# A change to a kernel

A Trainium2 kernel in raw Bass. Each change is traced through the code before it is run; then its result is given, and at the end why.

## The inputs

From the reference program:

~~~python
D_MODEL = 1024
BATCH = 1
SEQ = 256
DEPTH = 1
DEC_BATCH = 8
DEC_SEQ = 8
PAST_LEN = 1024
PAGE_SIZE = 128
H_A = 4
DK_A = 64
DV_A = 2 * DK_A
ROPE_THETA = 10000.0
Q_BLOCK = 128
H_M = 4
DH_M = 128
CONV_W = 4
M_CHUNK = 64
N_EXP = 32
TOP_K = 4
D_FF = D_MODEL
SWIGLU_LIMIT = 7.0
SWIGLU_ALPHA = 1.702
MOE_BLOCK = 128
EPS = 1e-6
W_QA = H_A * 2 * DK_A
W_VA = H_A * DV_A
W_M = H_M * DH_M
SPLIT_SIZES = (W_QA, W_QA, W_VA, W_M, W_M, W_M, W_M, 2 * H_M, D_MODEL, D_MODEL)
D_IN = sum(SPLIT_SIZES)
SPLIT_POINTS = tuple(sum(SPLIT_SIZES[: i + 1]) for i in range(len(SPLIT_SIZES) - 1))
kernel_name = "hybrid_diffattn_mlstm_moe_adaln_step"
F32 = jnp.float32
~~~

## The kernel

This version passes the check below. Parts that the changes do not touch are left out, as marked.

~~~python
from contextlib import ExitStack
import concourse.bass as bass
import numpy as np
from concourse import mybir
F32 = mybir.dt.float32
BF16 = mybir.dt.bfloat16
I32 = mybir.dt.int32
U32 = mybir.dt.uint32
ALU = mybir.AluOpType
ACT = mybir.ActivationFunctionType
AX = mybir.AxisListType.X
P = 128
D = 1024
KT = D // P
TP = 256
NB, TD = 8, 8
TS = NB * TD
NT = TP + TS
TILES = [(0, 128), (128, 128), (256, 64)]
H = 4
DK = 64
PAGES, PAGE = 8, 128
# ... lines 23 to 36 left out
SLOTS = 32
GROUPS = P // SLOTS
WIDE = FF // GROUPS
ROUNDS = -(-NT // SLOTS)
MAX_BLOCKS = NE + NT * TOPK // SLOTS
# ... lines 42 to 45 left out
AT_LATER = AT_BLOCKS + NE
AT_ROUND = AT_LATER + 1
AT_STEP = AT_ROUND + N_LIST
AT_ORDER = AT_STEP + N_LIST
N_INTS = AT_ORDER + NE
# ... lines 51 to 54 left out
        full = np.zeros((P, a.shape[1]), np.float32)
# ... lines 56 to 86 left out
        for j, (t0, m) in enumerate(TILES):
# ... lines 88 to 112 left out
def build(nc, I, O, const_at, n_const, n_keep, n_late):
    ctx = ExitStack()
    with ctx:
        def sb(name, shape, dt=F32):
            return ctx.enter_context(nc.sbuf_tensor(name, shape, dt))
        def sem(name):
            return ctx.enter_context(nc.semaphore(name))
        ring = sb("ring", [P, RING, UNIT])
        xT = sb("xT", [P, KT, NT])
        keep = sb("keep", [P, n_keep])
        vecT = sb("vecT", [P, 128])
# ... lines 124 to 133 left out
        ints = sb("ints", [1, N_INTS], I32)
        psum = ctx.enter_context(nc.psum_tensor("psum", [P, 8, 512], F32))
        def const(name, rows=P):
            a, m = const_at[name]
            if a + m <= n_keep:
                return keep[0:rows, a:a + m]
            if a >= n_late:
                return late_const[0:rows, a - n_late:a - n_late + m]
            return front_const[0:rows, a - n_keep:a - n_keep + m]
        class Area:
            def __init__(self, start):
                self.at = start
            def take(self, *shape):
                m = int(np.prod(shape))
                v = region[:, self.at:self.at + m]
                self.at += m
                assert self.at <= REGION, self.at
                if len(shape) == 2:
                    v = v.rearrange("p (a b) -> p a b", a=shape[0])
                if len(shape) == 3:
                    v = v.rearrange("p (a b c) -> p a b c", a=shape[0], b=shape[1])
                return v
        front_area = Area(0)
        front_const = front_area.take(n_late - n_keep)
        A = Area(front_area.at)
# ... lines 159 to 165 left out
        kTb = A.take(H, PAGES * PAGE)
# ... lines 167 to 212 left out
        tail_rows = raw_p.rearrange("p a b -> p (a b)")[:, 0:D]
# ... lines 214 to 216 left out
        cs_rows = cv.rearrange("p a b -> p (a b)")[:, 0:D]
        ada_rows = [tile.rearrange("p a b -> p (a b)")[:, 0:512] for tile in (hmT[:], h_rms, hr)]
        G = Area(front_area.at)
        sg = G.take(KT, NT)
        mT = G.take(KT, NT)
        E = Area(0)
        h2_tok = E.take(3, D)
        accT = E.take(KT, NT)
        fin_at = E.at
        bias_f32 = Area(E.at + KT * NT).take(2 * FF)
# ... lines 227 to 233 left out
        fin_junk = E.take(512)
# ... lines 235 to 237 left out
        E.at = max(E.at, fin_at + KT * NT + 2 * FF)
# ... lines 239 to 243 left out
        part_logits = fin_junk[:, 0:NT]
        split_rows = Area(E.at).take(2 * NT)
# ... lines 246 to 254 left out
        bd_rows = E.take(D)
        plan = E.take(2 + ROUNDS)
        begun = E.take(N_LIST)
        shift_logits = E.take(NE)
        active = E.take(N_LIST)
        least_row = E.take(NE)
        least8 = E.take(8)
        step_row = E.take(2 * NE + 1)
# ... lines 263 to 277 stand in the diff
        place_weight = spare[0:3 * NE, 0:2 * NT]
        weight_hot = spare[0:3 * NE, 2 * NT:2 * NT + P]
        split_f32 = split_rows[0:3 * NE, :]
        gu_bias = oT[:].rearrange("p h t -> p (h t)").bitcast(BF16)[0:3 * NE, 0:2 * FF]
        V_ADA, V_G1, V_G2, V_GF, V_WC, V_BC, V_GS, V_GM = 0, 48, 56, 64, 72, 104, 112, 113
        LAM, NLAM, COEF, GS = small[:, 0:4], small[:, 4:5], small[:, 5:6], small[:, 6:7]
        MX, LS, RC = small[:, 8:12], small[:, 12:16], small[:, 16:20]
# ... lines 285 to 287 left out
        EPS_COL = small[:, 48:49]
        pool_act = small[0:1, 49:50]
        BF = small[32:32 + H, 30:31]
        SC = small[:, 32:40]
# ... lines 292 to 389 left out
        weights_spread = sem("weights_spread")
        slot_found = sem("slot_found")
        selw_ready = sem("selw_ready")
        y_copied = sem("y_copied")
        combined = sem("combined")
# ... lines 395 to 403 stand in the diff
            k = turn.get(pool, 0)
            turn[pool] = k + 1
            b = pool[k % len(pool)]
            if used[b]:
                pe.wait_ge(bank_free[b], used[b])
            used[b] += 1
            groups[key] = (b, used[b])
            return psum[:, b, :]
        def bank(*key):
            return psum[:, groups[key][0], :]
        def full(*key):
            return bank_full[groups[key][0]], groups[key][1]
        def full_sem(*key):
            return bank_full[groups[key][0]]
        def drained(*key):
            return bank_free[groups[key][0]], groups[key][1]
        def free_sem(*key):
            return bank_free[groups[key][0]]
# ... lines 422 to 446 left out
        for i, (name, n_dma) in enumerate(units):
# ... lines 448 to 463 left out
        W_IN = I["w_in"]
        PIECE = {"q": 0, "k": 512, "v": 1024, "qm": 1536, "km": 2048, "vm": 2560, "om": 3072,
                 "ga0": 3592, "ga1": 4104, "gb0": 4616, "gb1": 5128}
        def unit_source(name):
            w, i = name[0], name[-1]
            if w == "ada":
                g = name[1]
                return I["w_ada"].rearrange("(k p) c -> p k c", p=P)[:, 2 * i:2 * i + 2,
# ... lines 472 to 474 left out
            if w in ("upa", "upb"):
                return I["w_up_a" if w == "upa" else "w_up_b"].rearrange("(k p) c -> p k c", p=P), 4
            if w in ("wo0", "wo1"):
                k = 4 * int(w[2])
                return I["w_out"].rearrange("(k p) c -> p k c", p=P)[:, k:k + 4, :], 4
            assert w == "C"
            return I["state_C"].rearrange("b h d e -> d (b h) e"), 32
        def load_pages(engine, name):
            cache = I["cache_k" if name[0] == "K" else "cache_v"]
            dst = unit(name, PAGES)
            for g in range(PAGES):
                at = PAGES * name[1] + g
# ... lines 487 to 493 stand in the diff
        def _(pe):
            def mm(out, lhsT, rhs, start, stop):
                return pe.matmul(out, lhsT, rhs, start=start, stop=stop, skip_group_check=True)
            ident = const("ident")
            ones = const("causal")[:, P:2 * P]
# ... lines 499 to 502 left out
            for k in range(KT):
                last = pe.transpose(out[:, 9 * k:9 * k + 9], c_rows[0:9, P * k:P * k + P], ident[0:9, 0:9])
            last.then_inc(full_sem("cT"), 1)
            pe.wait_ge(x_in, 48)
            for j, (t0, n) in enumerate(TILES):
                for half in range(2):
                    out = claim(pe, ALLB, "xT", j, half)
                    for i in range(4):
                        k = 4 * half + i
                        last = pe.transpose(out[:, P * i:P * i + n], x_tok[0:n, j, P * k:P * k + P],
                                            ident[0:n, 0:n])
                    last.then_inc(full_sem("xT", j, half), 1)
            CHUNK = [slice(32 * c, 32 * c + 32) for c in range(4)]
            def ada_first(half, rows):
                key = ("ada", 0, half)
                if rows == 0:
                    claim(pe, (6,), *key)
                out = bank(*key)
                name = ("ada", 0, 2 * half + rows)
                pe.wait_ge(*landed(name))
                w = unit(name, 4)
                for j in range(4):
                    k = 4 * rows + j
# ... lines 526 to 528 left out
                if rows == 0:
# ... lines 530 to 535 left out
            def turn_ada_first(half):
                pe.wait_ge(*drained("ada", 0, half))
                out = claim(pe, (7,), "adaT", 0, half)
                for q in range(2):
                    last = pe.transpose(out[:, P * q:P * q + P],
                                        ada_rows[0][:, 256 * half + P * q:256 * half + P * q + P], ident)
                last.then_inc(full_sem("adaT", 0, half), 1)
            def ada(g, rows):
                if rows[0] == 0:
                    claim(pe, ALLB, "ada", g)
                out = bank("ada", g)
                for i in rows:
# ... lines 548 to 562 left out
            def turn_ada(g):
                pe.wait_ge(*drained("ada", g))
                out = claim(pe, ALLB, "adaT", g)
                for q in range(4):
                    last = pe.transpose(out[:, P * q:P * q + P], ada_rows[g][:, P * q:P * q + P], ident)
# ... lines 568 to 571 left out
            pe.transpose(out[:, 0:117], vec_rows[0:117, :], ident[0:117, 0:117]).then_inc(full_sem("vec"), 1)
# ... lines 573 to 618 left out
            def turn_heads(name, j):
# ... lines 620 to 623 left out
                for h in range(H):
                    last = pe.transpose(out[:, P * h:P * h + n], src[0:n, P * h:P * h + P], ident[0:n, 0:n])
# ... lines 626 to 646 left out
                       kT[DK * c:DK * c + DK, h, 0:P * (qb + 1)], True, True).then_inc(full_sem("S", i, c), 1)
# ... lines 648 to 682 left out
            for i, (h, qb) in enumerate(items):
# ... lines 684 to 688 left out
                for t in range(qb + 1):
                    last = pe.transpose(out[:, P * t:P * t + P], s_pair[:, i % 2, 0, P * t:P * t + P], ident)
                last.then_inc(full_sem("aT", i), 1)
                if i:
                    att_values(i - 1)
            att_values(len(items) - 1)
            def turn_keys(b, pages=range(PAGES)):
# ... lines 696 to 702 stand in the diff
                if pages[-1] == PAGES - 1:
                    last_use[("K", b)] = full("kTb", b, PAGES - 1)
            HEAD = [slice(32 * h, 32 * h + 32) for h in range(H)]
            def dec_scores(b):
                for half in range(2):
                    out = claim(pe, (4 + half,), "Sd", b, half)
                    for g in range(4 * half, 4 * half + 4):
                        pe.wait_ge(*drained("kTb", b, g))
                    for h in range(H):
                        last = mm(out[HEAD[h], :], q_blocks[:, b, HEAD[h]],
                                  kTb[:, h, 512 * half:512 * half + 512], True, True)
                    last.then_inc(full_sem("Sd", b, half), 1)
                out = claim(pe, (2,), "Sn", b)
                for h in range(H):
                    last = mm(out[HEAD[h], 0:TS], q_blocks[:, b, HEAD[h]], kT[:, h, TP:NT], True, True)
# ... lines 718 to 722 left out
            for b in range(NB):
                pe.wait_ge(dec_exp, b + 1)
                for half in range(2):
                    out = claim(pe, (6 + half,), "pT", b, half)
                    for i in range(4):
                        g = 4 * half + i
                        last = pe.transpose(out[:, P * i:P * i + P], p_dec[:, P * g:P * g + P], ident)
                    last.then_inc(full_sem("pT", b, half), 1)
                out = claim(pe, (3,), "pTn", b)
                pe.transpose(out[0:TS, 0:P], p_dec[:, PAGES * PAGE:PAGES * PAGE + TS], ident)\
# ... lines 733 to 745 left out
                for h in range(H):
                    last = mm(out[HEAD[h], 0:P], pTn[0:TS, HEAD[h]], va[0:TS, 2, P * h:P * h + P],
# ... lines 748 to 754 left out
                pe.transpose(out[:, 0:P], o_rows, ident).then_inc(full_sem("odT", b), 1)
            pe.wait_ge(o_squared, 1)
            for h in range(H):
                out = claim(pe, LOW, "oss", h)
                mm(out[:, 0:NT], ones, o_sq[:, h, :], True, True).then_inc(full_sem("oss", h), 1)
# ... lines 760 to 791 left out
            pe.transpose(out[:, 192:224], n_rows[0:32, :], ident[0:32, 0:32]).then_inc(full_sem("cs"), 1)
# ... lines 793 to 813 left out
            c0 = unit(("C", 0), 32)
            for j in range(3):
                pe.wait_ge(*drained("vm", j))
            for h in range(H):
# ... lines 818 to 826 left out
                mm(out[0:TS, 384:448], ck[:, TP:NT], cq[:, TP:NT], True, True).then_inc(full_sem("st", h), 1)
# ... lines 828 to 849 left out
                for half in range(2):
                    out = claim(pe, ALLB, "Cs", h, half)
                    rows = slice(32 * half, 32 * half + 32)
# ... lines 853 to 872 left out
                mm(out[:, TP:NT], ones, qe, False, True).then_inc(full_sem("den", h), 1)
# ... lines 874 to 877 left out
                mm(out[:, 0:NT], ones, hsq, True, True).then_inc(full_sem("hss", h), 1)
# ... lines 879 to 881 left out
            pe.transpose(out[0:36, 0:P], nT, ident).then_inc(full_sem("n_out"), 1)
# ... lines 883 to 911 left out
            mm(ss2[:, 0:NT], ones, x1_sq[:, KT - 1, :], False, True).then_inc(full_sem("ss2"), 1)
# ... lines 913 to 920 left out
            for j, (t0, n) in enumerate(TILES):
                rows = out[0:n, NE * j:NE * j + NE]
# ... lines 923 to 1013 left out
            mm(out[:, 2 * NE:3 * NE], ones, mask[:, 1, :], False, True)
            for i in range(3):
                mm(out[0:NE, 128:129], mask[:, i, :], ones[:, 0:1], i == 0, i == 2)
            for i in range(3):
                last = mm(out[0:1, 160:160 + NE], ones[:, 0:1], mask[:, i, :], i == 0, i == 2)
# ... lines 1019 to 1028 left out
            mm(out[0:NE, 0:NE], ones[0:1, 0:NE], step_row[0:1, 0:NE], True, True)
            mm(out[0:NE, NE:NE + 1], step_row[0:1, 0:NE], ones[0:1, 0:1], True, True)\
# ... lines 1031 to 1035 left out
            mm(out[0:1, 2 * NE:3 * NE], const("number", NE), reached[0:NE, 2, :], True, True)\
# ... lines 1037 to 1043 left out
            mm(out[0:1, 0:N_LIST], ones[0:NE, 0:1], begun[0:NE, :], True, True)
            mm(out[0:1, P:P + N_LIST], plan[0:NE, 0:1], begun[0:NE, :], True, True)
            mm(out[0:1, 2 * P:2 * P + N_LIST], const("number", NE), active[0:NE, :], True, True)\
# ... lines 1047 to 1049 left out
            for name, rows in (("wT", wts), ("placeT", eq)):
                out = claim(pe, SIDE, name)
                for j, (t0, n) in enumerate(TILES):
                    for g in range(3):
                        last = mm(out[NE * g:NE * g + NE, t0:t0 + n], rows[0:n, j, :], ident[0:n, 0:n], True, True)
# ... lines 1055 to 1067 left out
            later = pe.value_load(ints[0:1, AT_LATER:AT_LATER + 1], min_val=NE - 1, max_val=MAX_BLOCKS - 1)
            expert_now, expert_last = pe.alloc_register("expert_now"), pe.alloc_register("expert_last")
            pe.reg_mov(expert_last, 0)
            pe.reg_mov(expert_now, pe.value_load(ints[0:1, AT_STEP + 1:AT_STEP + 2], min_val=0, max_val=NE - 1))
            with pe.Fori(0, later) as p:
                expert_block(p + 1, nc.snap(expert_now, min_val=0, max_val=NE - 1),
                             nc.snap(expert_last, min_val=0, max_val=NE - 1),
                             lambda: pe.value_load(ints[0:1, bass.ds(p + (AT_STEP + 2), 1)], min_val=0, max_val=NE))
            blocks = later + 1
# ... lines 1077 to 1081 left out
            down_half(0, NE - 1, False)
            pe.wait_ge(y_copied, blocks)
            pe.wait_ge(selw_ready, blocks)
            combine(0)
            pe.wait_ge(gate_clamped, blocks)
# ... lines 1087 to 1112 stand in the diff
            return s, own_count[s.name]
        def over(ap, axis, n):
            v = ap.unsqueeze(axis)
            shape = list(v.shape)
            shape[axis] = n
            return v.to_broadcast(shape)
        @block.vector
        def _(dve):
# ... lines 1121 to 1125 left out
            iota, valid = const("iota"), const("valid")
            ident = const("ident")
            step(dve.memset(M0[:, 0:1], 0.0))
            step(dve.memset(tok_rstd, 1.0))
            dve.memset(EPS_COL, EPS).then_inc(eps_set, 1)
# ... lines 1131 to 1146 left out
            for j, (t0, n) in enumerate(TILES):
                dve.wait_ge(*full("xT", j, 0))
                src = bank("xT", j, 0).rearrange("p (k t) -> p k t", k=4)[:, :, 0:n]
                dve.tensor_copy(xT[:, 0:4, t0:t0 + n], src).then_inc(free_sem("xT", j, 0), 1)
            for j in range(3):
                for half in range(2):
                    dve.wait_ge(*drained("xT", j, half))
            dve.wait_ge(root1, 1)
            step(dve.reciprocal(tok_rstd, tok_rstd))
            for j, (t0, n) in enumerate(TILES):
                last = dve.tensor_scalar(rstd_diag[0:n, t0:t0 + n], ident[0:n, 0:n], tok_rstd[0:n, j:j + 1], None,
# ... lines 1158 to 1160 left out
            for half in range(2):
                at = slice(4 * half, 4 * half + 4)
                last = dve.tensor_tensor(hT[:, at, :], xT[:, at, :], over(bank("rstd1")[:, 0:NT], 1, 4), ALU.mult)
            last.then_inc(free_sem("rstd1"), 1)
            dve.wait_ge(*drained("rstd1"))
            def ada_bias(g):
                dve.wait_ge(*full("adaT", g))
                turned = bank("adaT", g).rearrange("p (q c r) -> p c q r", q=4, c=4)[:, :, :, 0:9]
                bias = vecT[:, V_ADA + 16 * g:V_ADA + 16 * g + 16].rearrange("p (c q) -> p c q", c=4)
                dve.tensor_tensor(modT[:, 16 * g:16 * g + 16, :].rearrange("p (c q) r -> p c q r", c=4), turned,
                                  over(bias, 3, 9), ALU.add)\
                    .then_inc(free_sem("adaT", g), 1)
                dve.wait_ge(*drained("adaT", g))
            def ada_bias_first(half):
                dve.wait_ge(*full("adaT", 0, half))
                for s in range(2):
                    turned = bank("adaT", 0, half).rearrange("p (q s c r) -> p s c q r", q=4, s=2, c=2)[
                        :, s, :, 0:2, 0:9]
                    at = 8 * s + 4 * half
                    bias = vecT[:, V_ADA + at:V_ADA + at + 4].rearrange("p (c q) -> p c q", c=2)
                    last = dve.tensor_tensor(modT[:, at:at + 4, :].rearrange("p (c q) r -> p c q r", c=2), turned,
                                             over(bias, 3, 9), ALU.add)
# ... lines 1183 to 1197 left out
            dve.tensor_copy(vecT[:, 0:117], bank("vec")[:, 0:117]).then_inc(free_sem("vec"), 1)
# ... lines 1199 to 1223 left out
            for w in "qk":
                for j, (t0, n) in enumerate(TILES):
# ... lines 1226 to 1239 left out
                    for part in range(1 if j < 2 else 2):
                        rows = slice(n * part, n * part + n)
# ... lines 1242 to 1249 left out
            for h in range(H):
                for c in range(2):
                    rows = slice(DK * c, DK * c + DK)
# ... lines 1253 to 1265 left out
                    dve.tensor_tensor(s_pair[:, i % 2, c, 0:n], bank("S", i, c)[:, 0:n], am[:, 256 - n:256],
                                      ALU.add).then_inc(free_sem("S", i, c), 1)
# ... lines 1268 to 1288 left out
            def key_pages(b):
                if b:
                    dve.wait_ge(*full("Sn", b - 1))
                for g in KEY_PAGES["dve"]:
                    dve.wait_ge(*full("kTb", b, g))
                    dve.tensor_copy(kTb[:, :, PAGE * g:PAGE * g + PAGE],
                                    bank("kTb", b, g).rearrange("p (h k) -> p h k", h=H))\
                        .then_inc(free_sem("kTb", b, g), 1)
                    dve.wait_ge(*drained("kTb", b, g))
# ... lines 1298 to 1310 left out
            for b in range(NB):
# ... lines 1312 to 1332 left out
                turned = bank("odT", b)[:, 0:P].rearrange("p (h z) -> p h z", h=H)[:, :, 0:2 * TD]
# ... lines 1334 to 1367 left out
            def conv(m0):
                for m in range(m0, m0 + 4):
                    dve.wait_ge(*drained("qm" if m < 4 else "km", m % 4))
                    cp, cs_ = cv[:, m, 0:TP], cv[:, m, TP:NT].rearrange("p (b t) -> p b t", b=NB)
                    for tap in range(4):
                        w = vecT[:, V_WC + 8 * tap + m:V_WC + 8 * tap + m + 1]
                        sp_, ss_ = raw_p[:, m, tap:tap + TP], raw_s[:, m, :, tap:tap + TD]
                        if tap == 0:
                            bias = vecT[:, V_BC + m:V_BC + m + 1]
# ... lines 1377 to 1420 left out
            dve.tensor_copy(uw[0:TS, 2, :], bank("uw")[0:TS, 16:24]).then_inc(free_sem("uw"), 1)
# ... lines 1422 to 1430 left out
            c0 = unit(("C", 0), 32)
            step(dve.memset(q_lanes, 0.0))
            for h in range(H):
# ... lines 1434 to 1448 left out
                dve.tensor_tensor(v_blk[0:TS], over(vm[0:TS, 2, P * h:P * h + P], 1, 4),
                                  over(const("blkind4", TS), 2, P), ALU.mult).then_inc(kw_ready, 1)
# ... lines 1451 to 1556 left out
            for m in range(KT):
                dve.wait_ge(*full("wo", m))
                gated_add(m, bank("wo", m), 16, "wo", m)
                dve.tensor_tensor(x1_sq[:, m, :], xT[:, m, :], xT[:, m, :], ALU.mult).then_inc(x1_squared, 1)
# ... lines 1561 to 1579 left out
            dve.tensor_copy(logits[0:TS, 2, :], lg[0:TS, 2, :]).then_inc(free_sem("logit"), 1)
# ... lines 1581 to 1608 left out
            def slot_weights(b, round_):
                dve.wait_ge(weights_spread, b + 1)
                dve.tensor_scalar(selwT, psum[:, B_SUM, 0:NT], place[:, round_], None, ALU.is_equal)\
                    .then_inc(slot_found, 1)
                dve.wait_ge(slot_found, b + 1)
                dve.tensor_tensor(selwT, selwT, psum[:, B_SUM + 1, 0:NT], ALU.mult).then_inc(selw_ready, 1)
# ... lines 1615 to 1634 left out
            dve.tensor_tensor(plan[0:NE, 2:1 + ROUNDS], pp[0:NE, 128:129].to_broadcast([NE, ROUNDS - 1]),
                              const("rounds", NE), ALU.is_gt).then_inc(free_sem("pos"), 1)
# ... lines 1637 to 1694 left out
            dve.tensor_copy(ints[0:1, AT_ROUND:AT_ROUND + N_LIST], plan_row[0:1, :]).then_inc(tables, 1)
            dve.wait_ge(*own(tables))
            def first_weights():
# ... lines 1698 to 1704 left out
                for rows in (3 * NE, 2 * NE, NE):
                    step(dve.tensor_copy(place_weight[0:rows, :], split_f32[0:rows, :]))
                    if rows > NE:
                        rest = split_f32[0:rows - NE, :]
                        step(dve.tensor_tensor(rest, rest, place_weight[0:rows - NE, :], ALU.subtract))
# ... lines 1710 to 1714 left out
            def expert_block(b, next_column, next_expert, last_expert, last_round, first):
# ... lines 1716 to 1719 left out
                if not first:
                    hot_weights(last_expert)
                    slot_weights(b - 1, last_round)
# ... lines 1723 to 1746 left out
            expert_block(0, bass.ds(dve.value_load(
                ints[0:1, AT_COLUMN + 1:AT_COLUMN + 2], min_val=0, max_val=ROUNDS * NE - 1), 1),
                bass.ds(dve.value_load(ints[0:1, AT_EXPERT + 1:AT_EXPERT + 2], min_val=0, max_val=NE), 1),
# ... lines 1750 to 1752 left out
            later = dve.value_load(ints[0:1, AT_LATER:AT_LATER + 1], min_val=NE - 1, max_val=MAX_BLOCKS - 1)
            with dve.Fori(0, later) as p:
                b = p + 1
                next_column = dve.value_load(ints[0:1, bass.ds(b + (AT_COLUMN + 1), 1)], min_val=0,
                                             max_val=ROUNDS * NE - 1)
                last_expert = dve.value_load(ints[0:1, bass.ds(p + AT_EXPERT, 1)], min_val=0, max_val=NE - 1)
                last_round = dve.value_load(ints[0:1, bass.ds(p + AT_ROUND, 1)], min_val=0, max_val=ROUNDS - 1)
                next_expert = dve.value_load(ints[0:1, bass.ds(b + (AT_EXPERT + 1), 1)], min_val=0, max_val=NE)
                expert_block(b, bass.ds(next_column, 1), bass.ds(next_expert, 1), bass.ds(last_expert, 1),
                             bass.ds(last_round, 1), False)
            hot_weights(bass.ds(dve.value_load(ints[0:1, AT_ORDER + NE - 1:AT_ORDER + NE], min_val=0,
                                               max_val=NE - 1), 1))
            steps[0], steps[1] = 0, tail_step
            gates = modT[:, 40:48, :].rearrange("p (c r) s -> p r c s", r=2)
            x_pairs = xT[:].rearrange("p (c r) t -> p r c t", r=2)
            def add_samples(r, src, part):
                add = fin_add[:, 256 * part:256 * part + 256].rearrange("p (m b t) -> p m b t", m=4, b=NB)
                step(dve.tensor_tensor(add, src[:, :, TP:NT].rearrange("p m (b t) -> p m b t", b=NB),
                                       over(gates[:, r, :, 1:9], 3, TD), ALU.mult))
                x_s = x_pairs[:, r, :, TP:NT]
                step(dve.tensor_tensor(x_s, x_s, add.rearrange("p m b t -> p m (b t)"), ALU.add))
# ... lines 1774 to 1787 stand in the diff
            for c in range(4):
                last = add_prompt(0, sums, c)
            last.then_inc(x2_ready, 1)
            dve.wait_ge(*own(x2_ready))
            dve.wait_ge(combined, 2 * later + 2)
            step(dve.tensor_tensor(acc_pairs[:, 1], acc_pairs[:, 1], psum[:, B_GATE:B_GATE + GROUPS, 0:NT], ALU.add))
# ... lines 1794 to 1806 stand in the diff
                return act.activation(out, src, ACT.Copy)
            norms = [0]
            def root(t):
                norms[0] += 1
                act.wait_ge(mean_inverse, norms[0])
                act.activation(t, t, ACT.Sqrt).then_inc(mean_root, 1)
# ... lines 1813 to 1816 left out
            act.activation(pool_act, EPS_COL[0:1, :], ACT.Sqrt)
            act.wait_ge(x_in, 48)
            for j, (t0, n) in enumerate(TILES):
                act.activation(x_junk[0:n, :], x_tok[0:n, j, :], ACT.Square, accum_out=tok_rstd[0:n, j:j + 1])\
                    .then_inc(x_squared, 1)
                act.wait_ge(*own(x_squared))
            act.activation(tok_rstd, tok_rstd, ACT.Sqrt, bias=EPS_COL, scale=1.0 / D).then_inc(root1, 1)
            for j, (t0, n) in enumerate(TILES):
                act.wait_ge(*full("xT", j, 1))
                src = bank("xT", j, 1).rearrange("p (k t) -> p k t", k=4)[:, :, 0:n]
                copy(xT[:, 4:8, t0:t0 + n], src).then_inc(free_sem("xT", j, 1), 1)
                act.wait_ge(*drained("xT", j, 1))
            for k in range(KT):
                act.wait_ge(gain_ready, k // 4 + 1)
                act.activation(hT[:, k, 0:TP], hT[:, k, 0:TP], ACT.Identity, bias=modT[:, k, 0:1],
                               scale=gainT[:, 0, k, 0:1]).then_inc(h_shifted, 1)
            def shift_prompt(shift_m):
                for k in range(KT):
                    act.wait_ge(h_scaled, k + 1)
                    act.activation(hT[:, k, 0:TP], hT[:, k, 0:TP], ACT.Identity,
                                   bias=modT[:, shift_m + k, 0:1]).then_inc(h_shifted, 1)
# ... lines 1838 to 1840 left out
            def heads_T(name, j):
                t0, n = TILES[j]
# ... lines 1843 to 1848 left out
            for j, (t0, n) in enumerate(TILES):
# ... lines 1850 to 1861 left out
            def exps(i):
                n = P * (items[i][1] + 1)
                act.wait_ge(att_max, i + 1)
                for c in range(2):
                    col = 2 * (i % 2) + c
                    act.activation(s_pair[:, i % 2, c, 0:n], s_pair[:, i % 2, c, 0:n], ACT.Exp,
                                   bias=MX[:, col:col + 1], scale=DK ** -0.5,
                                   accum_out=LS[:, col:col + 1]).then_inc(att_exp, 1)
# ... lines 1870 to 1876 left out
            for i, (h, qb) in enumerate(items):
# ... lines 1878 to 1895 left out
            def key_pages(b, pages=KEY_PAGES["act"]):
                if b:
                    act.wait_ge(*full("Sn", b - 1))
                for g in pages:
                    act.wait_ge(*full("kTb", b, g))
                    copy(kTb[:, :, PAGE * g:PAGE * g + PAGE],
                         bank("kTb", b, g).rearrange("p (h k) -> p h k", h=H))\
                        .then_inc(free_sem("kTb", b, g), 1)
                    act.wait_ge(*drained("kTb", b, g))
            nk = PAGES * PAGE
            def dec_exps(b):
# ... lines 1907 to 1909 left out
                for half in range(2):
                    act.activation(p_dec[:, 512 * half:512 * half + 512], bank("Sd", b, half),
                                   ACT.Exp, bias=SC[:, 2:3], scale=DK ** -0.5,
                                   accum_out=SC[:, 3 + half:4 + half])\
                        .then_inc(free_sem("Sd", b, half), 1)
                    act.wait_ge(*drained("Sd", b, half))
                act.activation(p_dec[:, nk:nk + TS], s_new, ACT.Exp, bias=SC[:, 2:3],
                               scale=DK ** -0.5, accum_out=SC[:, 5:6]).then_inc(dec_exp, 1)
# ... lines 1918 to 1921 left out
            for b in range(NB):
# ... lines 1923 to 1929 left out
                copy(pTn[0:TS, :], bank("pTn", b)[0:TS, 0:P]).then_inc(free_sem("pTn", b), 1)
# ... lines 1931 to 1953 left out
            act.activation(rows_t[0:H, :], rows_t[0:H, :], ACT.Exp, scale=-1.0).then_inc(act_step, 1)
            act.wait_ge(act_step, 1)
            act.activation(rows_t[0:H, :], rows_t[0:H, :], ACT.Ln, bias=1.0).then_inc(f_ln, 1)
# ... lines 1957 to 1977 left out
            act.activation(rowsR[0:H, NT:2 * NT], rows_t[0:H, :], ACT.Exp, scale=-1.0).then_inc(m_exp, 1)
# ... lines 1979 to 1991 left out
            for h in range(H):
# ... lines 1993 to 1999 left out
                act.activation(dT[0:TS, 384:448], dT[0:TS, 384:448], ACT.Exp).then_inc(d_exp, 1)
# ... lines 2001 to 2023 left out
            act.activation(rstd[:], bank("ss2")[:, 0:NT], ACT.Sqrt, bias=EPS_COL, scale=1.0 / D)\
                .then_inc(mean_root2, 1)
            act.wait_ge(*own(mean_root2))
            act.activation(pool_act, EPS_COL[0:1, :], ACT.Exp).then_inc(free_sem("ss2"), 1)
# ... lines 2028 to 2031 left out
            for j, (t0, n) in enumerate(TILES):
# ... lines 2033 to 2047 left out
            def expert_block(b, first):
# ... lines 2049 to 2051 left out
                act.activation(act_s, act_g, ACT.Sigmoid, scale=ALPHA).then_inc(gate_sig, 1)
# ... lines 2053 to 2059 left out
            act.wait_ge(tables, 1)
            later = act.value_load(ints[0:1, AT_LATER:AT_LATER + 1], min_val=NE - 1, max_val=MAX_BLOCKS - 1)
            copy_rows(0, True)
            expert_block(1, False)
            with act.Fori(1, later) as p:
# ... lines 2065 to 2088 stand in the diff
            for name, n in (("b_ada", 48), ("g_norm1", 8), ("g_norm2", 8), ("g_final", 8), ("w_conv", 32),
                            ("b_conv", 8), ("g_subln", 1), ("g_mnorm", 4)):
                src = I[name].rearrange("a b -> (a b)").rearrange("(r c) -> r c", c=P)
                pool.dma_start(vec_rows[row:row + n, :], src).then_inc(vec_in, 16)
                row += n
            for i, name in enumerate(("lambda_q1", "lambda_k1", "lambda_q2", "lambda_k2")):
                pool.dma_start(lam_rows[:, i, :], I[name].to_broadcast([P, DK])).then_inc(table_in, 16)
            with nc.allow_non_contiguous_dma(reason="a few words"):
                pool.dma_start(small[0:H, 21:29], I["state_m"].rearrange("b h -> h b")).then_inc(table_in, 16)
                pool.dma_start(small[0:H, 29:30], I["b_gates"].rearrange("o h -> h o")[0:H])\
                    .then_inc(table_in, 16)
                pool.dma_start(BF, I["b_gates"].rearrange("o h -> h o")[H:2 * H])\
                    .then_inc(table_in, 16)
            for w, tile_, name in (("k", k_rot, "k"), ("v", va, "v")):
                for j, (t0, n) in enumerate(TILES):
# ... lines 2104 to 2110 left out
            for i, (name, n_dma) in enumerate(units):
# ... lines 2112 to 2116 left out
            pool.dma_start(cs_rows[0:24, :], I["state_conv"]).then_inc(mrows_in, 16)
            pool.dma_start(n_rows[0:32, :], I["state_n"]).then_inc(mrows_in, 16)
# ... lines 2119 to 2138 left out
            pool.wait_ge(hm_ready, 1)
            for part in range(3):
                pool.dma_start(bias_f32[NE * part:NE * part + NE, :], I["b_gu"]).then_inc(bias_in, 16)
            pool.dma_start(late_const, I["const"][:, n_late:n_const]).then_inc(moe_in, 16)
            pool.dma_start(w_rt, I["w_router"].rearrange("(k p) e -> p k e", p=P)).then_inc(moe_in, 16)
# ... lines 2144 to 2149 stand in the diff
                pool.wait_ge(x1_summed, m)
            pool.wait_ge(rstd2_ready, 1)
            pool.wait_ge(*full("part_logits"))
            for k in range(KT):
                pool.tensor_tensor(hT[:, k, :], hT[:, k, :], rstd[:], ALU.mult).then_inc(h_scaled, 1)
# ... lines 2155 to 2158 left out
            for i, n in enumerate(LANDED_APART):
# ... lines 2160 to 2164 left out
            with pool.Fori(1, NE) as e:
                before = pool.value_load(ints[0:1, bass.ds(e + (AT_BLOCKS - 1), 1)], min_val=1,
                                         max_val=MAX_BLOCKS)
                filled = nc.snap(16 * e, [mybir.EngineType.Pool])
                for i, n in enumerate(LANDED_APART):
# ... lines 2170 to 2177 left out
        def _(sp):
            sp.dma_start(c_rows[0:1, :], I["c_prompt"]).then_inc(c_in, 16)
            sp.dma_start(c_rows[1:9, :], I["c_sample"]).then_inc(c_in, 16)
            sp.dma_start(keep[:], I["const"][:, 0:n_keep]).then_inc(const_in, 16)
            x = I["x_prompt"]
            for j in range(2):
                sp.dma_start(x_tok[:, j, :], x[P * j:P * j + P, :]).then_inc(x_in, 16)
            sp.dma_start(x_tok[0:TS, 2, :], I["x_sample"]).then_inc(x_in, 16)
            sp.dma_start(ints[0:1, 0:64], I["page_table"]).then_inc(page_in, 16)
            for i, (name, n_dma) in enumerate(units):
                if name == ("v", 0):
                    sp.dma_start(front_const, I["const"][:, n_keep:n_late]).then_inc(front_in, 16)
# ... lines 2190 to 2202 left out
                elif name[0:2] == ("ada", 0):
                    half, rows = name[2] // 2, name[2] % 2
                    for part in range(2):
                        at = D * part + 512 * half
                        sp.dma_start(unit(name, 4)[:, :, 512 * part:512 * part + 512],
                                     I["w_ada"].rearrange("(k p) c -> p k c", p=P)[:, 4 * rows:4 * rows + 4,
# ... lines 2209 to 2213 left out
            gu = I["w_gu"].rearrange("e (p c j) f -> e c p j f", c=4, j=2)
            dn = I["w_down"].rearrange("e (p h r) f -> e h p r f", h=2, r=4)
# ... lines 2216 to 2237 left out
            with sp.Fori(1, NE - 1) as e:
                before = sp.value_load(ints[0:1, bass.ds(e + (AT_BLOCKS - 1), 1)], min_val=1,
                                       max_val=MAX_BLOCKS)
# ... lines 2241 to 2246 left out
            expert_weights(bass.ds(sp.value_load(ints[0:1, AT_ORDER + NE - 1:AT_ORDER + NE], min_val=0,
                                                 max_val=NE - 1), 1), sp.value_load(
# ... lines 2249 to 2255 left out
            sp.dma_start(O["y_sample"], y_out[0:TS, 2, :]).then_inc(y_stored, 16)
# ... lines 2257 to 2277 left out
def kernel(**inputs):
# ... lines 2279 to 2283 left out
    I = {"const": nc.dram_tensor("in_const", pack.shape, F32, kind="ExternalInput").ap()}
    for name, shape in _INS.items():
        a = np.ascontiguousarray(inputs[name]).reshape(shape)
        arrays["in_" + name] = a
        I[name] = nc.dram_tensor("in_" + name, shape, mybir.dt.from_np(a.dtype), kind="ExternalInput").ap()
# ... lines 2289 to 2293 left out
~~~

## The check

Each version is built for the chip and then run in the instruction-level simulator with its race detector on. The run must end, and the outputs must be finite and agree with the reference within bounds. A version can fail by a data race, a semaphore race, a deadlock, NaN or inf, wrong values, a read of memory that it has not written, or a refusal by the build. The simulator fills memory that was never written with NaN and refuses most reads of bytes that still belong to an earlier tile. The race detector takes semaphore waits and drains, with what follows from them, as order. Queue order serves between TensorE's matmuls and transposes, except in the row-tile case below; on another engine it does not order a compute instruction's write after an earlier compute instruction's read, whatever the distance. It also counts as data races, when nothing orders them, two engines on one PSUM bank and 32-partition quadrant, reads included; two matmuls from different row tiles of one tiling mode into one bank and quadrant; and two Pool instructions in which different Q7 cores both read or both write the same 16 partitions, the cores being counted from each operand's start partition. A wait on an engine's compute instruction covers its earlier compute instructions. Most reads of SBUF or PSUM bytes last written under another tensor's name are refused, padding included.

## Change 1, to the kernel above

~~~diff
--- before.py
+++ after.py
@@ -263,15 +263,16 @@
         step_of = E.take(3)
         reached = E.take(3, NE)
         plan_row = E.take(N_LIST)
+        fin_ss = E.take(6)
         fin_rstd = E.take(3)
-        gain_diag = E.take(KT, P)
+        fin_gain = E.take(D)
         x1_sq = Area(REGION - KT * NT).take(KT, NT)
         landing = [region[:, REGION + KT * NT - UNIT:REGION + KT * NT]]
         assert E.at <= REGION - KT * NT
         pos = E.take(3, ROUNDS * NE)
         y_out = h2_tok
         y_pairs = y_out.rearrange("p j (c r f) -> p j r c f", r=2, f=P)
-        fin_sq = Area(0).take(2, KT // 2, NT)
+        gain_pairs = fin_gain.rearrange("p (c r f) -> p r c f", r=2, f=P)
         top_ix = sb("top_ix", [P, 3, 8], U32)
         least_ix = sb("least_ix", [1, 8], U32)
         spare = hmT[:].rearrange("p h t -> p (h t)").bitcast(BF16)
@@ -395,9 +396,12 @@
         added = sem("added")
         x2_ready = sem("x2_ready")
         x2_squared = sem("x2_squared")
-        fin_rstd_set = sem("fin_rstd_set")
-        gain_set = sem("gain_set")
+        fin_ss_set = sem("fin_ss_set")
+        gain_in = sem("gain_in")
+        fin_summed = sem("fin_summed")
+        fin_root = sem("fin_root")
         fin_inverse = sem("fin_inverse")
+        y_gained = sem("y_gained")
         y_stored = sem("y_stored")
         groups, used, turn = {}, [0] * 8, {}
         def claim(pe, pool, *key):
@@ -487,7 +491,7 @@
                 page = engine.value_load(ints[0:1, at:at + 1], min_val=0, max_val=N_POOL - 1)
                 engine.dma_start(dst[:, g, :], cache[bass.ds(page, 1), :, :].rearrange("o p c -> p (o c)"))\
                     .then_inc(landed(name)[0], 16)
-        KEY_PAGES = {"act": (0, 1, 5, 7), "dve": (2, 3, 4, 6)}
+        KEY_PAGES = {"act": (0, 1, 3, 5, 7), "dve": (2, 4, 6)}
         B_GATE, B_UP, B_Y, B_HG, B_SUM = 0, 1, 2, 3, 4
         block = ctx.enter_context(nc.Block())
         @block.tensor
@@ -696,7 +700,7 @@
                 pe.wait_ge(*landed(("K", b)))
                 kc = unit(("K", b), PAGES)
                 for g in pages:
-                    out = claim(pe, (0, 1), "kTb", b, g)
+                    out = claim(pe, (0, 1, 2), "kTb", b, g)
                     for h in range(H):
                         last = pe.transpose(out[:, P * h:P * h + P], kc[:, g, P * h:P * h + P], ident)
                     last.then_inc(full_sem("kTb", b, g), 1)
@@ -1087,26 +1091,16 @@
             pe.wait_ge(up_clamped, blocks)
             pe.wait_ge(hgT_copied, blocks + 1)
             combine(1, B_GATE)
-            pe.wait_ge(gain_set, 1)
             for r in range(2):
                 pe.wait_ge(x2_ready, r + 1)
                 outs = [claim(pe, ((4, 5, 6), (0, 1, 2))[r], "y", j, r) for j in range(3)]
-                if r == 0:
-                    fin_ss = claim(pe, (7,), "fin_ss")
                 for c in range(KT // 2):
                     if r:
                         pe.wait_ge(x2_ready, c + 2)
-                    m = 2 * c + r
                     for j, (t0, n) in enumerate(TILES):
-                        last = mm(outs[j][0:n, P * c:P * c + P], xT[:, m, t0:t0 + n], gain_diag[:, m, :], True, True)
+                        last = pe.transpose(outs[j][0:n, P * c:P * c + P], xT[:, 2 * c + r, t0:t0 + n], ident)
                         if c == KT // 2 - 1:
                             last.then_inc(full_sem("y", j, r), 1)
-                for c in range(KT // 2):
-                    pe.wait_ge(x2_squared, 1 if r == 0 else 2 + c // 2)
-                    for j, (t0, n) in enumerate(TILES):
-                        last = mm(fin_ss[0:n, j:j + 1], fin_sq[:, r, c, t0:t0 + n], ones[:, 0:1],
-                                  (r, c, j) == (0, 0, 0), r == 1 and c == KT // 2 - 1)
-            last.then_inc(full_sem("fin_ss"), 1)
         own_count = {}
         def own(s):
             own_count[s.name] = own_count.get(s.name, 0) + 1
@@ -1774,14 +1768,15 @@
             def add_prompt(r, src, c):
                 x_p = x_pairs[:, r, c, 0:TP]
                 return dve.scalar_tensor_tensor(x_p, src[:, c, 0:TP], gates[:, r, c, 0:1], x_p, ALU.mult, ALU.add)
+            last_round = bass.ds(dve.value_load(ints[0:1, bass.ds(later + AT_ROUND, 1)], min_val=0,
+                                                max_val=ROUNDS - 1), 1)
+            dve.memset(fin_ss, 1.0).then_inc(fin_ss_set, 1)
             dve.wait_ge(added, 2 * later)
             for c in range(4):
                 last = add_prompt(0, acc_pairs[:, 0], c)
             step(last)
-            slot_weights(later, bass.ds(dve.value_load(ints[0:1, bass.ds(later + AT_ROUND, 1)], min_val=0,
-                                                       max_val=ROUNDS - 1), 1))
+            slot_weights(later, last_round)
             add_samples(0, acc_pairs[:, 0], 0)
-            dve.memset(fin_rstd, 1.0).then_inc(fin_rstd_set, 1)
             dve.wait_ge(combined, 2 * later + 1)
             sums = psum[:, B_SUM:B_SUM + GROUPS, 0:NT]
             add_samples(0, sums, 1)
@@ -1794,13 +1789,28 @@
             add_samples(1, acc_pairs[:, 1], 0)
             for c in range(4):
                 add_prompt(1, acc_pairs[:, 1], c).then_inc(x2_ready, 1)
-            dve.wait_ge(*drained("fin_ss"))
+            def rows(tile, j, r):
+                return tile[0:TILES[j][1], j, r]
+            def turned(j, r):
+                return bank("y", j, r)[0:TILES[j][1], :].rearrange("p (c f) -> p c f", c=4)
+            dve.wait_ge(gain_in, 16)
+            for i, (j, r) in enumerate(((0, 0), (1, 0), (2, 0), (1, 1))):
+                dve.wait_ge(x2_squared, i + 1)
+                dve.tensor_tensor(rows(y_pairs, j, r), turned(j, r), gain_pairs[0:TILES[j][1], r], ALU.mult)\
+                    .then_inc(y_gained, 1)
+            dve.wait_ge(x2_squared, 6)
+            fin = fin_ss.rearrange("p (j r) -> p j r", j=3)
+            dve.tensor_tensor(fin_rstd, fin[:, :, 0], fin[:, :, 1], ALU.add).then_inc(fin_summed, 1)
+            dve.wait_ge(fin_root, 1)
             dve.reciprocal(fin_rstd, fin_rstd).then_inc(fin_inverse, 1)
             dve.wait_ge(*own(fin_inverse))
-            for j, r in ((0, 0), (0, 1), (2, 1)):
-                n = TILES[j][1]
-                dve.tensor_scalar(y_pairs[0:n, j, r], bank("y", j, r)[0:n, :].rearrange("p (c f) -> p c f", c=4),
-                                  fin_rstd[0:n, j:j + 1], None, ALU.mult).then_inc(free_sem("y", j, r), 1)
+            dve.wait_ge(y_gained, 1)
+            dve.tensor_scalar(rows(y_pairs, 0, 0), rows(y_pairs, 0, 0), fin_rstd[:, 0:1], None, ALU.mult)\
+                .then_inc(free_sem("y", 0, 0), 1)
+            for j, r in ((0, 1), (2, 1)):
+                dve.scalar_tensor_tensor(rows(y_pairs, j, r), turned(j, r), fin_rstd[0:TILES[j][1], j:j + 1],
+                                         gain_pairs[0:TILES[j][1], r], ALU.mult, ALU.mult)\
+                    .then_inc(free_sem("y", j, r), 1)
         @block.scalar
         def _(act):
             def copy(out, src):
@@ -2065,24 +2075,23 @@
                 copy_rows(p, False)
                 expert_block(p + 1, False)
             act.activation(pool_act, EPS_COL[0:1, :], ACT.Sqrt)
-            for m in range(KT):
-                last = act.activation(gain_diag[:, m, :], const("ident"), ACT.Copy, scale=vecT[:, V_GF + m:V_GF + m + 1])
-            last.then_inc(gain_set, 1)
             copy_rows(later, False, 4)
-            x_pairs = xT[:].rearrange("p (c r) t -> p r c t", r=2)
-            for r, c0, c1, ready in ((0, 0, 4, 1), (1, 0, 2, 3), (1, 2, 4, 5)):
-                act.wait_ge(x2_ready, ready)
-                act.activation(fin_sq[:, r, c0:c1, :], x_pairs[:, r, c0:c1, :], ACT.Square).then_inc(x2_squared, 1)
-            act.wait_ge(fin_rstd_set, 1)
-            act.wait_ge(*full("fin_ss"))
-            act.activation(fin_rstd[:, 0:2], bank("fin_ss")[:, 0:2], ACT.Sqrt, bias=EPS_COL, scale=1.0 / D)
-            act.activation(fin_rstd[0:TS, 2:3], bank("fin_ss")[0:TS, 2:3], ACT.Sqrt, bias=EPS_COL[0:TS, :],
-                           scale=1.0 / D).then_inc(free_sem("fin_ss"), 1)
+            act.wait_ge(fin_ss_set, 1)
+            for i, (j, r) in enumerate(((0, 0), (1, 0), (2, 0), (1, 1), (0, 1), (2, 1))):
+                n = TILES[j][1]
+                act.wait_ge(*full("y", j, r))
+                if i:
+                    act.wait_ge(x2_squared, i)
+                act.activation(fin_junk[0:n, :], bank("y", j, r)[0:n, :], ACT.Square,
+                               accum_out=fin_ss[0:n, 2 * j + r:2 * j + r + 1]).then_inc(x2_squared, 1)
+            act.wait_ge(fin_summed, 1)
+            act.activation(fin_rstd, fin_rstd, ACT.Sqrt, bias=EPS_COL, scale=1.0 / D).then_inc(fin_root, 1)
             act.wait_ge(fin_inverse, 1)
-            for j, r in ((1, 0), (1, 1), (2, 0)):
+            for (j, r), gained in (((1, 0), 2), ((1, 1), 4), ((2, 0), 3)):
                 n = TILES[j][1]
-                act.activation(y_pairs[0:n, j, r], bank("y", j, r)[0:n, :].rearrange("p (c f) -> p c f", c=4), ACT.Copy,
-                               scale=fin_rstd[0:n, j:j + 1]).then_inc(free_sem("y", j, r), 1)
+                act.wait_ge(y_gained, gained)
+                act.activation(y_pairs[0:n, j, r], y_pairs[0:n, j, r], ACT.Copy, scale=fin_rstd[0:n, j:j + 1])\
+                    .then_inc(free_sem("y", j, r), 1)
         @block.gpsimd
         def _(pool):
             row = 0
@@ -2144,6 +2153,7 @@
             pool.dma_start(b_rt, I["b_router"].to_broadcast([P, NE])).then_inc(moe_in, 16)
             pool.wait_ge(bd_cleared, 1)
             pool.dma_start(bd_rows[0:NE, :], I["b_down"]).then_inc(moe_in, 16)
+            pool.dma_start(fin_gain, I["g_final"].to_broadcast([P, D])).then_inc(gain_in, 16)
             for m in range(1, KT - 1):
                 pool.wait_ge(x1_squared, m + 1)
                 pool.tensor_tensor(x1_sq[:, 0, :], x1_sq[:, 0, :], x1_sq[:, m, :], ALU.add).then_inc(x1_summed, 1)
~~~

### Trace

1. The hunks, in order.
   - Allocation: `fin_ss` (6 floats) is added, `gain_diag` (KT×P = 1024) becomes `fin_gain` (D = 1024), and `fin_sq` goes.
   - Semaphores: `fin_rstd_set` and `gain_set` go; `fin_ss_set`, `gain_in`, `fin_summed`, `fin_root` and `y_gained` come.
   - `KEY_PAGES`: page 3 moves from DVE to ACT.
   - `kTb`: pool (0, 1) becomes (0, 1, 2).
   - PE tail: matmuls with `gain_diag` become transposes; the bank 7 `fin_ss` group is removed.
   - DVE tail: `last_round` is loaded earlier, `fin_ss` is preset, gains are multiplied and the final scaling is split.
   - ACT tail: six Squares with `accum_out`, one Sqrt, three in-place copies.
   - Pool: one broadcast DMA into `fin_gain`.

2. Space. `fin_gain` replaces an equal size, so E grows by 6 floats. `assert E.at <= REGION - KT * NT` still keeps `fin_gain` below `x1_sq`. `pos` starts at or below REGION−2560. `REGION` and the takes before it are partly left out, so the total cannot be formed; growth is 24 bytes per partition. `split_rows` is 640 floats from an earlier `E.at`; `bd_rows` (1024) lies between it and the new names, so neither overlaps it.

3. Who writes `fin_gain` before its read? The Pool DMA adds 16 to `gain_in`, and DVE does `dve.wait_ge(gain_in, 16)` before the first use. Does the DMA hit bytes still in use? The fin zone is raised to at least `fin_at + KT*NT + 2*FF` = 5632+2560+2048 = 10240, and `fin_gain` comes after `bd_rows` beyond that. G ends at `front_area.at` + 5120; the front constant size is not printed. The DMA follows `pool.wait_ge(hm_ready, 1)` and `pool.wait_ge(bd_cleared, 1)`, the same gates under which `bd_rows` is filled. Which A tiles lie under these exact bytes is left out; the printed waits put mLSTM's end first. `I["g_final"]` is two-dimensional by its other use `rearrange("a b -> (a b)")`; a leading 1 suits `to_broadcast([P, D])`, though the shape line is left out.

4. Key pages. 8 batches × 8 pages give 64 claims over three banks: batch 0 takes 0,1,2,0,1,2,0,1; batch 1 begins at bank 2. Both engines' tuples together hold pages 0 to 7 once each. `Sn` also claims (2,). Can PE overwrite an undrained `Sn`? `claim` does `pe.wait_ge(bank_free[b], used[b])`, so no. Can the claim wait for ever? `kTb(1, 0)` in bank 2 needs `Sn(0)` drained. Of `Sn(0)`, DVE's `key_pages(1)` waits only for full; whether DVE drains `Sn(0)` before entering `key_pages(1)` stands in left-out lines. The printed lines show no cycle. `dec_scores` waits for all eight drains before the `Sn` claim, so a batch's own order is sound.

5. The rotation counter is keyed by the pool tuple, so `turn[(0,1,2)]` is now shared with "y", r=1. If these are the only users, 64 mod 3 = 1 and j = 0,1,2 get banks 1,2,0. Three successive claims are distinct in any rotation, and readers use `bank("y", j, r)` through `groups`, so no number is hard-wired.

6. PE tail. `pe.transpose(outs[j][0:n, P*c:P*c+P], xT[:, 2*c+r, t0:t0+n], ident)`: the input is [128, n], the output [n, 128], fp32, with a 128×128 identity. At n = 64 the output has 64 rows. The column blocks fill one bank, 512 fp32. The removed `gain_set` wait guarded only `gain_diag`, which no longer exists. `x2_ready` reaches 1 after the r=0 sums and then 2 to 5; PE waits r+1 and c+2, hence 5 at c=3. DVE's reads of banks 4–7 precede `x2_ready` 1, and its `step`ped read of banks 0–3 precedes count 2. Nothing collides there.

7. Are the bank readers ordered? ACT waits `full("y", j, r)` and squares in the order (0,0),(1,0),(2,0),(1,1),(0,1),(2,1). DVE reads item i only after `x2_squared` i+1, so its read of a bank follows ACT's read. The last two banks are read by DVE after `fin_root`, which follows all six. While ACT squares (1,0) in one bank, DVE reads (0,0) in another. The Trainium skill's rule that ACT and DVE on one bank and quadrant collide, reads included, is met.

8. `fin_ss`. DVE sets all six columns to 1.0, and ACT waits `fin_ss_set`. Column 2j+r gets rows 0:n; rows 64–127 of columns 4 and 5 keep 1.0, so nothing unwritten is read. DVE adds the pairs after `x2_squared` 6, ACT takes the root after `fin_summed`, DVE inverts after `fin_root`. All 128×3 values of `fin_rstd` are written by the add. The squares are of ungained x2, which is what the old `fin_sq` summed.

9. `fin_junk` is rewritten six times, each behind `act.wait_ge(x2_squared, i)`. `fin_add` has its own printed name, but its allocation is left out. `part_logits` shares `fin_junk` but belongs to the router, whose results precede the expert tables.

10. Output. `y_pairs` and `gain_pairs` both map column 256c+128r+f, and `turned` is [n, 4, 128], matching. Could writing y into `h2_tok` run early? The write follows `full("y",0,0)`, whose PE increment covers earlier PE reads. The old `fin_sq` lay at the same bytes and was written after only `x2_ready` 1.

11. `y_gained` counts (0,0)=1, (1,0)=2, (2,0)=3, (1,1)=4; ACT waits 2, 4, 3 for (1,0), (1,1), (2,0). DVE waits 1 before its in-place scaling of (0,0). The six `free_sem` increments remain one each. `scalar_tensor_tensor` and `tensor_tensor` take one PSUM and one SBUF tensor, both from partition 0, so the single-PSUM-input rule holds.

12. The moved `last_round` load only reads `ints`, complete since `tables`. The `fin_ss` preset beside it touches bytes that E takes for `fin_ss` alone.

13. Weighing. No printed line yields a fault. The riskiest access is the early `fin_gain` DMA, closed as far as shown by `pool.wait_ge(hm_ready, 1)` and `bd_cleared`; next is bank 2 shared by `kTb` and `Sn`, closed against overwrite by `claim`, with a hang depending on unseen engine order. The forecast is that the version passes.

Verdict before the run: it passes the check (chance of passing: 75 in 100).

### Result

The version passed the check. It also gave the right result on a Trainium2 chip.

## Why change 1 passed

A near version failed with a data race:

~~~text
PsumBankConflict: PSUM bank conflict (core 0): DVE READ(psum) and the earlier Activation READ(psum) both use PSUM bank 5, partitions 0-31, and nothing orders them: the earlier instruction is Activation instruction #401 and engine DVE is only synchronized with Activation instructions through #399.
Prior Instruction I-5251 : ACT Activation wait:S[x2_squared]>=1 out=[dt.float32@region_set+7424:[[20680, 128], [1, 512]], dt.float32@region_set+14376:[[20680, 128], [1, 1]]] in=[dt.float32@psum_set+2560:[[4096, 128], [1, 512]], 0, 1, 0] func=ActivationFunctionType.Square  update:S[x2_squared]++1
[cut]
~~~

From that version to this one (the hunks that bear on the fault; one other is left out):

~~~diff
--- before.py
+++ after.py
@@ -1795,6 +1795,6 @@
                 return bank("y", j, r)[0:TILES[j][1], :].rearrange("p (c f) -> p c f", c=4)
             dve.wait_ge(gain_in, 16)
-            for i, (j, r) in enumerate(((1, 0), (2, 0), (0, 0), (1, 1))):
-                dve.wait_ge(*full("y", j, r))
+            for i, (j, r) in enumerate(((0, 0), (1, 0), (2, 0), (1, 1))):
+                dve.wait_ge(x2_squared, i + 1)
                 dve.tensor_tensor(rows(y_pairs, j, r), turned(j, r), gain_pairs[0:TILES[j][1], r], ALU.mult)\
                     .then_inc(y_gained, 1)
@@ -2078,15 +2078,15 @@
             copy_rows(later, False, 4)
             act.wait_ge(fin_ss_set, 1)
-            for r in range(2):
-                for j, (t0, n) in enumerate(TILES):
-                    act.wait_ge(*full("y", j, r))
-                    if r or j:
-                        act.wait_ge(x2_squared, 3 * r + j)
-                    act.activation(fin_junk[0:n, :], bank("y", j, r)[0:n, :], ACT.Square,
-                                   accum_out=fin_ss[0:n, 2 * j + r:2 * j + r + 1]).then_inc(x2_squared, 1)
+            for i, (j, r) in enumerate(((0, 0), (1, 0), (2, 0), (1, 1), (0, 1), (2, 1))):
+                n = TILES[j][1]
+                act.wait_ge(*full("y", j, r))
+                if i:
+                    act.wait_ge(x2_squared, i)
+                act.activation(fin_junk[0:n, :], bank("y", j, r)[0:n, :], ACT.Square,
+                               accum_out=fin_ss[0:n, 2 * j + r:2 * j + r + 1]).then_inc(x2_squared, 1)
             act.wait_ge(fin_summed, 1)
             act.activation(fin_rstd, fin_rstd, ACT.Sqrt, bias=EPS_COL, scale=1.0 / D).then_inc(fin_root, 1)
             act.wait_ge(fin_inverse, 1)
-            for (j, r), gained in (((1, 0), 1), ((1, 1), 4), ((2, 0), 2)):
+            for (j, r), gained in (((1, 0), 2), ((1, 1), 4), ((2, 0), 3)):
                 n = TILES[j][1]
                 act.wait_ge(y_gained, gained)
~~~

Each "y" bank now has two readers: ACT squares it, and DVE multiplies it by the gain. The easiest break is those two reads meeting. `dve.wait_ge(x2_squared, i + 1)` prevents it. ACT squares (0,0), (1,0), (2,0), (1,1), (0,1), (2,1) with one increment each, and DVE takes the first four in that same order, each after its own Square. The last two are read after `fin_root`, which follows all six.

The near version had only `dve.wait_ge(*full("y", j, r))`, which orders DVE behind PE but not behind ACT, and DVE began at (1,0). The message names ACT #401 with wait `x2_squared>=1` reading `psum_set+2560`. Since 2560 = 5×512, that is bank 5, the Square of (1,0). The DVE read is likely the first `tensor_tensor`. ACT's order changed too: in the old order the fourth Square was (0,1), so a count of 4 would not have covered (1,1).

The rule stands in the message and in the Trainium skill's PSUM page: two engines on one bank and quadrant collide, reads included, and the page reports wrong data on the chip. The near version on a chip: not run.

The trace in hindsight. Step 7 decided it: it matched DVE's `x2_squared` i+1 to ACT's order and named the read-read rule. Step 13 ranked the `fin_gain` DMA and bank 2 above it, though the near version broke at this pair of reads.

Step 10's last sentence is false: the old `fin_sq` "lay at the same bytes" as y, but it covered 2560 of the 3072 floats; and it "was written after only `x2_ready` 1" holds for r=0 alone, the r=1 halves having waited for 3 and 5. Step 9 is wrong in "each behind": `if i:` leaves the first Square without that wait, so only the five rewrites of `fin_junk` after it have one.

Steps 2, 3, 4 and 9 rested in part on left-out lines. The pass settles, for the checker, the space, the DMA into `fin_gain`, and bank 2 shared by `kTb` and `Sn` without deadlock. The chip run gave the right result.

To carry over. When a change gives a PSUM bank a second reading engine, check that the later of the two reads waits on the other reader's completion count, or on something that follows from it, and not just the producer's, and that both engines visit the banks in the order the count assumes.
